# A change to a kernel

A Trainium2 kernel in Tile. Each change is traced through the code before it is run; then its result is given, and at the end why.

## The inputs

From the reference program:

~~~python
D_MODEL = 1024
BATCH = 1
SEQ = 1024
DEPTH = 2
PLE_DIM = 256
EPS = 1e-6
MLA_HEADS = 4
MLA_Q_RANK = 384
MLA_KV_RANK = 256
MLA_NOPE = 128
MLA_ROPE = 64
MLA_V = 128
MLA_WIDTH = MLA_HEADS * MLA_V
ROPE_THETA = 10000.0
Q_BLOCK = 128
GLA_HEADS = 4
GLA_DK = 64
GLA_DV = 128
GLA_WIDTH = GLA_HEADS * GLA_DV
GLA_GATE_RANK = 16
GLA_TAU = 16.0
GLA_CHUNK = 64
D_MIX = MLA_WIDTH + GLA_WIDTH
IN_SPLITS = (
    MLA_Q_RANK,
    MLA_KV_RANK,
    MLA_ROPE,
    MLA_WIDTH,
    GLA_HEADS * GLA_DK,
    GLA_HEADS * GLA_DK,
    GLA_WIDTH,
    GLA_GATE_RANK,
    GLA_GATE_RANK,
    GLA_WIDTH,
)
D_IN = sum(IN_SPLITS)
kernel_name = "hymba_mla_gla_bidir_encoder"
_drawn_inputs = setup_inputs
def setup_inputs(seed: int = 0) -> dict:
    key = jax.random.key(seed)
    ks = jax.random.split(key, 24)
    nrm = lambda k, shape, fan_in: jax.random.normal(k, shape, jnp.float32) * fan_in ** -0.5
    gain = lambda k, shape: 1.0 + 0.02 * jax.random.normal(k, shape, jnp.float32)
    L = DEPTH
    x = jax.random.normal(ks[0], (BATCH, SEQ, D_MODEL), jnp.float32)
    p = jax.random.normal(ks[1], (DEPTH, BATCH, SEQ, PLE_DIM), jnp.float32)
    offs = jax.random.randint(ks[2], (BATCH, 1), 0, 1024, dtype=jnp.int32)
    positions = offs + jnp.arange(SEQ, dtype=jnp.int32)[None, :]
    return {
        "x": x,
        "p": p,
        "positions": positions,
        "ln_mix": gain(ks[3], (L, D_MODEL)),
        "w_in": nrm(ks[4], (L, D_MODEL, D_IN), D_MODEL),
        "mla_q_norm": gain(ks[5], (L, MLA_Q_RANK)),
        "w_uq": nrm(ks[6], (L, MLA_Q_RANK, MLA_HEADS * (MLA_NOPE + MLA_ROPE)), MLA_Q_RANK),
        "mla_kv_norm": gain(ks[7], (L, MLA_KV_RANK)),
        "w_ukv": nrm(ks[8], (L, MLA_KV_RANK, MLA_HEADS * (MLA_NOPE + MLA_V)), MLA_KV_RANK),
        "gla_w_gate_fwd": nrm(ks[9], (L, GLA_GATE_RANK, GLA_HEADS * GLA_DK), GLA_GATE_RANK),
        "gla_b_gate_fwd": 0.1 * jax.random.normal(ks[10], (L, GLA_HEADS * GLA_DK), jnp.float32),
        "gla_w_gate_bwd": nrm(ks[11], (L, GLA_GATE_RANK, GLA_HEADS * GLA_DK), GLA_GATE_RANK),
        "gla_b_gate_bwd": 0.1 * jax.random.normal(ks[12], (L, GLA_HEADS * GLA_DK), jnp.float32),
        "gla_out_norm": gain(ks[13], (L, GLA_DV)),
        "w_out": nrm(ks[14], (L, D_MIX, D_MODEL), D_MIX),
        "ple_norm": gain(ks[15], (L, D_MODEL)),
        "w_ple_gate": nrm(ks[16], (L, D_MODEL, D_MODEL), D_MODEL),
        "w_ple_proj": nrm(ks[17], (L, PLE_DIM, D_MODEL), PLE_DIM),
        "final_norm": gain(ks[18], (D_MODEL,)),
    }
def setup_inputs(seed=0):
    import zlib
    import numpy as np
    out = dict(_drawn_inputs(seed))
    spreads = {}
    factors = {'ln_mix': 2.869,
     'mla_q_norm': 8.0,
     'mla_kv_norm': 8.0,
     'gla_b_gate_fwd': 3.733,
     'gla_b_gate_bwd': 3.884,
     'gla_out_norm': 5.47,
     'ple_norm': 195.749,
     'final_norm': 24.372}
    for name, (base, spread) in spreads.items():
        noise = np.random.default_rng([zlib.crc32(name.encode()), seed]).standard_normal(out[name].shape)
        drawn = base * np.exp(spread * noise) if base else spread * noise
        out[name] = __import__('jax').numpy.asarray(drawn.astype(out[name].dtype))
    for name, factor in factors.items():
        out[name] = (out[name] * factor).astype(out[name].dtype)
    return out
~~~

## The kernel

This version passes the check below.

~~~python
from contextlib import ExitStack
import numpy as np
import concourse.bass as bass
import concourse.tile as tile
from concourse import mybir
from concourse._compat import with_exitstack
from concourse.masks import make_identity
F32 = mybir.dt.float32
F32R = mybir.dt.float32r
I32 = mybir.dt.int32
U32 = mybir.dt.uint32
AF = mybir.ActivationFunctionType
ALU = mybir.AluOpType
AX = mybir.AxisListType
PSUM = bass.MemoryType.PSUM
P = 128
S = 1024
D = 1024
DEPTH = 2
HC = 512
EPS = 1e-6
NH = 4
CH = 64
NCH = S // CH
TAU = 16.0
SCALE = 192.0 ** -0.5
T_SMALL, T_GQ, T_GK, T_GV, T_CKV, T_CQ, T_GG, T_GA = 0, 1, 3, 5, 9, 11, 14, 18
N_IN = 22
TAIL = (slice(0, 736), slice(736, 1024))
KEEP = (4, 5, 6, 7)
V_LN, V_QN, V_KVN, V_ON, V_PN, V_BG, V_LAYER = 0, 8, 11, 13, 14, 22, 26
V_FIN = DEPTH * V_LAYER
V_INV = V_FIN + 8
NV = V_INV + 1
BUFS = (41, 3, 2, 5)
WTAG = "aux"
ORDER = ("K0 R0 Q0 G0+ Z0 V0 K1 S0 Z1 V1 O0 S1 Q1 D0 Z2 G1 G2 P0 O1 S2 C0 Z3 D1 C1 N0 D2 O2 S3 G3 M0 A0 O3 X0 A1 E0 A2 A3+ H0 k0 T0 s0 v0 H2 k1+ s1 k2 b0 H1 k3 s2 y1 b1 H3+ s3 b2 v1 s4 y0 y3 b3 y2 s5 b4 w0 w1+ s6 w2 b5 w3+ s7 w4 b6 w5+ s8 w6 w7 b7",
         "Q0 K0 Z0 V0 S0 Z1 V1 S1 Q1 K1 Z2 G0 O0 S2 G1 Z3 G2+ C0 O1 D0 O2 S3 G3 C1 N0 D1 D2+ O3 M0 X0 A0 A1 E0 A2 k0 y2 H0 A3 T0 s0 v0 H3 k1+ s1 H1 b0 H2 s2 k2 b1 s3 y0 k3+ b2 v1 s4 y3 y1 b3 s5 b4 w0 w1+ s6 w2+ b5 w3 s7 w4 b6 w5+ s8 w6+ w7 b7")
ENG = dict(at="V", qi="V", qb="P", og="P", gate="P", sq="V", kT="A", put="A", o="A", ple="A", hadd="V")
TCKW = {"schedule_with_timeline_sim": True}
@with_exitstack
def hybrid_encoder(ctx: ExitStack, tc: tile.TileContext, xT, pT, pos, vecs, w_in, wq, wk, wv,
                   wz, w_out, w_gate, w_proj, outT, dbg=None):
    nc = tc.nc
    dbg = dbg or {}
    cp = ctx.enter_context(tc.tile_pool(name="const", bufs=1))
    wp = ctx.enter_context(tc.tile_pool(name="wp", bufs=2))
    rp = ctx.enter_context(tc.tile_pool(name="rp", bufs=BUFS[0]))
    sp = ctx.enter_context(tc.tile_pool(name="sp", bufs=BUFS[1]))
    pp = ctx.enter_context(tc.tile_pool(name="pp", bufs=2, space=PSUM))
    def dram(shape, name):
        return tc.dram_tile(shape, F32, name=name)
    ident = cp.tile([P, P], F32, name="ident")
    make_identity(nc, ident)
    ones = cp.tile([P, 1], F32, name="ones")
    nc.vector.memset(ones, 1.0)
    ones_r = cp.tile([P, P], F32R, name="ones_r")
    nc.vector.memset(ones_r.bitcast(F32), 1.0)
    mask = cp.tile([P, 2, CH], F32, name="mask")
    wide = cp.tile([P, P], F32, name="wide")
    for d, sgn in ((0, 1), (1, -1)):
        nc.vector.memset(wide, 1.0)
        nc.gpsimd.affine_select(out=wide, in_=wide, pattern=[[sgn, P]], compare_op=ALU.is_ge,
                                fill=0.0, base=0, channel_multiplier=-sgn)
        for half in (slice(0, CH), slice(CH, P)):
            nc.vector.tensor_copy(mask[half, d], wide[half, half])
    rmask = cp.tile([P, S], mybir.dt.bfloat16, name="rmask")
    nc.gpsimd.memset(rmask, 1.0)
    nc.gpsimd.memset(rmask.rearrange("p (n c) -> p n c", c=CH)[:, :, 0:1], 0.0)
    vec = cp.tile([P, NV], F32, name="vec")
    def bank2(tag="mm"):
        return pp.tile([P, 2, HC], F32, tag=tag, name="ps")
    def on(site):
        return {"P": nc.gpsimd, "V": nc.vector}[ENG[site]]
    def copy(site, dst, src):
        if ENG[site] == "A":
            nc.scalar.activation(dst, src, AF.Copy)
        else:
            nc.vector.tensor_copy(dst, src)
    other = [False]
    first = [True]
    def pick(tag):
        return {"mm": "aux", "aux": "mm"}[tag] if other[0] else tag
    def flat(t):
        return t.rearrange("p a b -> p (a b)")
    def st(shape=(P, S), dt=F32, name="st"):
        return sp.tile(list(shape), dt, tag="st", name=name)
    def mt(dt=F32, name="mt"):
        return rp.tile([P, S], dt, tag="r", name=name)
    def dump(name, ap):
        if name in dbg:
            nc.sync.dma_start(dbg[name], ap)
    def split(hi, lo, src, scale=None):
        if scale is not None:
            nc.scalar.activation(hi, src, AF.Copy, scale=scale)
            nc.vector.scalar_tensor_tensor(lo, src, scale, hi.bitcast(F32), op0=ALU.mult, op1=ALU.subtract)
            return
        nc.scalar.activation(hi, src, AF.Copy)
        nc.vector.tensor_tensor(lo, src, hi.bitcast(F32), op=ALU.subtract)
    def split_gain(hi, lo, src, g):
        nc.scalar.activation(hi, src, AF.Copy, scale=g)
        nc.vector.scalar_tensor_tensor(lo, src, g, hi.bitcast(F32), op0=ALU.mult, op1=ALU.subtract)
    def load_split(src, n, dst=None):
        raw = wp.tile([P, HC], F32, tag="wr", name="wr", bufs=BUFS[2])
        hi, lo = dst or (wp.tile([P, HC], F32R, tag=t, name=t, bufs=BUFS[3]) for t in ("wh", "wl"))
        with tc.high_priority():
            nc.sync.dma_start(raw[:, :n], src)
        nc.scalar.activation(hi[:, :n], raw[:, :n], AF.Copy)
        if first[0]:
            nc.gpsimd.tensor_tensor(lo[:, :n], raw[:, :n], hi[:, :n].bitcast(F32), op=ALU.subtract)
        else:
            nc.scalar.activation(lo[:, :n], raw[:, :n], AF.Copy, scale=-1.0)
            nc.gpsimd.dma_start(lo[:, :n], src, accum_op=ALU.add)
        return hi, lo
    def load_w8(src, keep=False):
        ops = []
        if keep:
            whole = mt(F32R, "kwh"), mt(F32R, "kwl")
        for half in range(2):
            c = slice(half * HC, (half + 1) * HC)
            hi, lo = load_split(src[:, c], HC, [t[:, c] for t in whole] if keep else None)
            ops += [(hi[:, k * P:(k + 1) * P], lo[:, k * P:(k + 1) * P]) for k in range(4)]
        return ops
    def mm3(ps, ws, xs):
        n = len(ws)
        for i, ((wh, wl), (xh, xl)) in enumerate(zip(ws, xs)):
            for j, (a, b) in enumerate(((wh, xh), (wl, xh), (wh, xl))):
                for c in range(2):
                    nc.tensor.matmul(ps[:, c, :], lhsT=a, rhs=b[:, c * HC:(c + 1) * HC],
                                     start=(i == 0 and j == 0), stop=(i == n - 1 and j == 2))
    def rstd(acc, width, n=S, tmp=st, res=mt, col=None):
        if isinstance(acc, tuple):
            mat, parts = ones_r.bitcast(F32), acc
        else:
            mat, parts = ones_r, (tmp(dt=F32R, name="sqh"), tmp(dt=F32R, name="sql"))
            split(parts[0][:, :n], parts[1][:, :n], acc)
        ps = flat(bank2("aux"))
        for c in range(0, n, HC):
            w = slice(c, min(c + HC, n))
            for i, part in enumerate(parts):
                nc.tensor.matmul(ps[:, w], lhsT=mat, rhs=part[:, w], start=(i == 0), stop=(i == len(parts) - 1))
        r = res(name="rstd")
        nb = n // 32
        nc.vector.transpose(r[:, :n], ps[:, :n])
        a = cp.tile([P, 32], F32, tag="nwa", name="nwa", bufs=2)[:, :nb]
        y = cp.tile([P, 32], F32, tag="nwy", name="nwy", bufs=2)[:, :nb]
        t = cp.tile([P, 32], F32, tag="nwt", name="nwt", bufs=2)[:, :nb]
        nc.vector.tensor_scalar(a, r[:, :n].rearrange("p (b i) -> p b i", i=32)[:, :, 0], 0.5 / width, 0.5 * EPS,
                                op0=ALU.mult, op1=ALU.add)
        nc.vector.tensor_scalar(y.bitcast(I32), a.bitcast(I32), 1, None, op0=ALU.arith_shift_right)
        nc.vector.tensor_scalar(y.bitcast(I32), y.bitcast(I32), -1.0, float(0x5F3759DF - 2 ** 22 - 2 ** 31),
                                op0=ALU.mult, op1=ALU.add)
        for _ in range(3):
            nc.vector.tensor_tensor(t, y, y, op=ALU.mult)
            nc.vector.tensor_tensor(t, t, a, op=ALU.mult)
            nc.vector.scalar_tensor_tensor(y, t, -1.5, y, op0=ALU.add, op1=ALU.mult)
        if col is not None:
            for g in range(4):
                nc.vector.tensor_copy(col[g * 32:(g + 1) * 32], y.rearrange("p (b g) -> p g b", g=4)[g * 32:(g + 1) * 32, g])
        nc.vector.transpose(r[:, :n], y.unsqueeze(2).to_broadcast((P, nb, 32)))
        return r
    class SquareSum:
        def __init__(self):
            self.acc = None
        def add(self, t, eng=None):
            if self.acc is None:
                self.acc = mt(name="acc")
                nc.scalar.activation(self.acc, t, AF.Square)
            else:
                q = st(name="sq")
                nc.scalar.activation(q, t, AF.Square)
                (eng or on("sq")).tensor_tensor(self.acc, self.acc, q, op=ALU.add)
    projd = [dram([8, P, S], f"projd{i}") for i in range(DEPTH)]
    h1d = dram([8, P, S], "h1d")
    cosd = dram([32, S], "cosd")
    sind = dram([32, S], "sind")
    def ple_projection(i):
        ops = []
        for k in range(2):
            raw = st(name="praw")
            hi, lo = mt(F32R, name="ph"), mt(F32R, name="pl")
            n = HC if (i, k) == (0, 0) else S
            for c in range(0, S, n):
                with ExitStack() as first:
                    if n == HC:
                        first.enter_context(tc.high_priority())
                    nc.sync.dma_start(raw[:, c:c + n], pT[i, k][:, c:c + n])
                split(hi[:, c:c + n], lo[:, c:c + n], raw[:, c:c + n])
            ops.append((hi, lo))
        for g in range(4):
            hi, lo = load_split(w_proj[i, g], HC)
            for c in range(2):
                ps = bank2()
                mm3(ps, [(hi[:, (k * 2 + c) * P:(k * 2 + c + 1) * P],
                          lo[:, (k * 2 + c) * P:(k * 2 + c + 1) * P]) for k in range(2)], ops)
                o = st(name="po")
                copy("ple", o, flat(ps))
                nc.sync.dma_start(projd[i][g * 2 + c], o)
    def rotary_tables():
        n = S // 4
        work = mt(name="rot")
        kk, ang, *rs = (work[:, i * n:(i + 1) * n] for i in range(4))
        posi = kk.bitcast(I32)
        for b in range(4):
            nc.sync.dma_start(posi[b * 32:(b + 1) * 32], pos[:, b * n:(b + 1) * n].to_broadcast((32, n)))
        nc.vector.tensor_copy(ang, posi)
        nc.vector.tensor_scalar(ang, ang, vec[:, V_INV:V_INV + 1], None, op0=ALU.mult)
        MAGIC = 12582912.0
        TWO_PI = 2.0 * np.pi
        C1 = 6.28125
        C2 = float(np.float32(np.round((TWO_PI - C1) * 2 ** 20) / 2 ** 20))
        C3 = float(np.float32(TWO_PI - C1 - C2))
        for r, dst, quarter in zip(rs, (sind, cosd), (0.0, 0.25)):
            nc.vector.tensor_scalar(kk, ang, 1.0 / TWO_PI, quarter, op0=ALU.mult, op1=ALU.add)
            nc.vector.tensor_scalar(kk, kk, MAGIC, None, op0=ALU.add)
            nc.vector.tensor_scalar(kk, kk, -MAGIC, None, op0=ALU.add)
            nc.vector.scalar_tensor_tensor(r, kk, -C1, ang, op0=ALU.mult, op1=ALU.add)
            nc.vector.scalar_tensor_tensor(r, kk, -C2, r, op0=ALU.mult, op1=ALU.add)
            nc.vector.scalar_tensor_tensor(r, kk, -C3, r, op0=ALU.mult, op1=ALU.add)
            if quarter:
                nc.vector.tensor_scalar(r, r, float(np.pi / 2), None, op0=ALU.add)
            nc.vector.tensor_scalar(r, r, 3.1415925, -3.1415925, op0=ALU.min, op1=ALU.max)
            nc.scalar.activation(r, r, AF.Sin)
            for b in range(4):
                nc.sync.dma_start(dst[:, b * n:(b + 1) * n], r[b * 32:(b + 1) * 32])
    ple_projection(0)
    nc.sync.dma_start(vec, vecs)
    xs = []
    sq = SquareSum()
    for k in range(8):
        raw = mt(name="xraw")
        nc.sync.dma_start(raw, xT[k])
        hi, lo = mt(F32R, "x0h"), mt(F32R, "x0l")
        split_gain(hi, lo, raw, vec[:, V_LN + k:V_LN + k + 1])
        sq.add(raw, nc.gpsimd if k % 2 else nc.vector)
        xs.append((hi, lo))
    for L in range(DEPTH):
        vb = L * V_LAYER
        def gv(off, j):
            return vec[:, vb + off + j:vb + off + j + 1]
        gad = dram([4, P, S], f"gad{L}")
        ygd = dram([4, P, S], f"ygd{L}")
        rc = cp.tile([P, 8], F32, tag="rc", name="rc", bufs=2)
        r_x = rstd(sq.acc, D, col=rc)
        afb = mt(name="afb").rearrange("p (d t c) -> p d t c", d=2, c=CH)
        nc.gpsimd.memset(afb, 0.0)
        wzr = st(name="wzr")[0:32, 0:HC]
        wzt = mt(F32R, name="wzt")[:, 0:HC]
        nc.sync.dma_start(wzr, wz[L])
        nc.scalar.activation(wzt[0:32], wzr, AF.Copy)
        nc.scalar.activation(wzt[32:64], wzr, AF.Copy)
        nc.vector.tensor_tensor(wzt[64:96], wzr, wzt[0:32].bitcast(F32), op=ALU.subtract)
        def in_tile(t, tag="mm"):
            ps = bank2(pick(tag))
            mm3(ps, load_w8(w_in[L, t]), xs)
            return ps
        def in_small():
            ps = in_tile(T_SMALL)
            o = mt(name="small")
            nc.vector.tensor_tensor(o[0:32], flat(ps)[0:32], r_x[0:32], op=ALU.mult)
            lr = mt(F32R, name="lr")
            nc.scalar.activation(lr[0:32], o[0:32], AF.Copy)
            nc.vector.tensor_tensor(lr[32:64], o[0:32], lr[0:32].bitcast(F32), op=ALU.subtract)
            nc.scalar.activation(lr[64:96], o[0:32], AF.Copy)
            nc.vector.tensor_tensor(o[64:128], flat(ps)[64:128], r_x[64:128], op=ALU.mult)
            return o, lr
        def in_qk(t, j, scale, tag="mm"):
            ps = flat(in_tile(t + j, tag))
            pair = (mt(name="gqk0"), mt(name="gqk1"))
            for o, own, other in ((pair[0], slice(0, CH), slice(CH, P)), (pair[1], slice(CH, P), slice(0, CH))):
                nc.vector.scalar_tensor_tensor(o[own], ps[own], scale, r_x[own], op0=ALU.mult, op1=ALU.mult)
                nc.sync.dma_start(o[other], o[own])
            return pair
        def in_v(pair):
            ps = [flat(bank2(tag)).rearrange("p (t c) -> p t c", c=2 * P) for tag in ("mm", "aux")]
            for b in range(4):
                src = w_in[L, T_GV + 2 * pair + b // 2]
                hi, lo = load_split(src[:, (b % 2) * HC:(b % 2 + 1) * HC], HC)
                for k in (2 * b, 2 * b + 1):
                    c = slice((k % 2) * 2 * P, (k % 2 + 1) * 2 * P)
                    for t in range(8):
                        tok = slice(t * P, (t + 1) * P)
                        for n, (x_, w_) in enumerate(((xs[k][0], hi), (xs[k][0], lo), (xs[k][1], hi))):
                            nc.tensor.matmul(ps[t // 4][:, t % 4, :], lhsT=x_[:, tok], rhs=w_[:, c],
                                             start=(k == 0 and n == 0 and t % 2 == 0),
                                             stop=(k == 7 and n == 2 and t % 2 == 1))
            res = []
            for half in range(2):
                v = mt(name="gv").rearrange("p (t c) -> p t c", c=2 * P)
                nc.vector.tensor_tensor(v, ps[half], rc[:, half * 4:half * 4 + 4].unsqueeze(2).to_broadcast((P, 4, 2 * P)),
                                        op=ALU.mult)
                res.append(v)
            return [[res[t // 4][:, t % 4, h * P:(h + 1) * P] for t in range(8)] for h in range(2)]
        def in_gate(t, j, tile=st):
            ps = in_tile(t + j)
            o = tile(name="gate")
            nc.vector.tensor_tensor(o, flat(ps), r_x, op=ALU.mult)
            nc.scalar.activation(o, o, AF.Silu)
            return o
        def in_ga(j):
            nc.sync.dma_start(gad[j], in_gate(T_GA, j))
        def gla_decay(h, q2, k2):
            ps = bank2("aux")
            for c in range(2):
                nc.tensor.matmul(ps[:, c, :], lhsT=wzt[0:96, h * P:(h + 1) * P], rhs=lr[0:96, c * HC:(c + 1) * HC],
                                 start=True, stop=True)
            z, a = mt(name="z"), mt(name="a")
            bg = gv(V_BG, h)
            nc.scalar.activation(z, flat(ps), AF.Identity, bias=bg)
            nc.scalar.activation(a, flat(ps), AF.Abs, bias=bg)
            nc.scalar.activation(a, a, AF.Exp, scale=-1.0)
            nc.scalar.activation(a, a, AF.Ln, bias=1.0)
            nc.vector.scalar_tensor_tensor(z, z, 0.0, a, op0=ALU.min, op1=ALU.subtract)
            b = mt(name="b")
            nc.vector.tensor_tensor_scan(b[0:CH], rmask[0:CH], z[0:CH], 0.0, op0=ALU.mult, op1=ALU.add)
            nc.vector.tensor_tensor_scan(b[CH:P, ::-1], rmask[CH:P], z[CH:P, ::-1], 0.0, op0=ALU.mult, op1=ALU.add)
            b3 = b.rearrange("p (n c) -> p n c", c=CH)
            ref = cp.tile([P, NCH], F32, tag="ref", name="ref", bufs=2)
            last = cp.tile([P, NCH], F32, tag="last", name="last", bufs=2)
            for rows, ri, li in ((slice(0, CH), CH // 2 - 1, CH - 1), (slice(CH, P), CH // 2, 0)):
                nc.vector.tensor_copy(ref[rows], b3[rows, :, ri])
                nc.vector.tensor_copy(last[rows], b3[rows, :, li])
            d = mt(name="d")
            nc.vector.tensor_tensor(d.rearrange("p (n c) -> p n c", c=CH), b3,
                                    ref.unsqueeze(2).to_broadcast((P, NCH, CH)), op=ALU.subtract)
            nc.vector.tensor_tensor(ref, last, ref, op=ALU.subtract)
            nc.scalar.activation(ref, ref, AF.Exp, scale=1.0 / TAU)
            nc.scalar.activation(last, last, AF.Exp, scale=1.0 / TAU)
            beta, alpha = ref, last
            qi = mt(name="qi")
            nc.scalar.activation(qi, d, AF.Exp, scale=1.0 / TAU)
            nc.scalar.activation(d, d, AF.Exp, scale=-1.0 / TAU)
            nc.scalar.activation(b, b, AF.Exp, scale=1.0 / TAU)
            nc.vector.tensor_tensor(d, d, k2, op=ALU.mult)
            nc.vector.tensor_tensor(k2.rearrange("p (n c) -> p n c", c=CH), d.rearrange("p (n c) -> p n c", c=CH),
                                    beta.unsqueeze(2).to_broadcast((P, NCH, CH)), op=ALU.mult)
            on("qi").tensor_tensor(qi, qi, q2, op=ALU.mult)
            on("qb").tensor_tensor(b, b, q2, op=ALU.mult)
            return qi, d, b, k2, alpha
        def gla_state(h, v, dec):
            qi, ki, qb, ks_, alpha = dec
            fp = flat(bank2("aux"))
            for t in range(8):
                nc.tensor.transpose(out=fp[:, t * P:(t + 1) * P], in_=ks_[:, t * P:(t + 1) * P], identity=ident)
            kT = mt(name="kT")
            copy("kT", kT, fp)
            kT = kT.rearrange("p (a b) -> p a b", b=P)
            s0, s1 = (mt(name=n).rearrange("p (n c) -> p n c", c=P) for n in ("s0", "s1"))
            nc.gpsimd.memset(s0[0:CH, 0, :], 0.0)
            nc.gpsimd.memset(s1[CH:P, 7, :], 0.0)
            for half in range(2):
                pu = bank2("aux")
                for j in range(8):
                    c = half * 8 + j
                    rows = slice((c % 2) * CH, (c % 2) * CH + CH)
                    nc.tensor.matmul(pu[:, j % 2, (j // 2) * P:(j // 2 + 1) * P], lhsT=kT[rows, c // 2, :],
                                     rhs=v[c // 2][rows], start=True, stop=True)
                u4 = pu.rearrange("p b (n c) -> p n b c", c=P)
                def put(dst, src):
                    copy("put", dst, src)
                if half == 0:
                    put(s0[0:CH, 1:7, :].rearrange("p (n b) c -> p n b c", b=2), u4[0:CH, 0:3])
                    put(s0[0:CH, 7, :], u4[0:CH, 3, 0, :])
                    put(s1[0:CH, 0, :], u4[0:CH, 3, 1, :])
                    put(s0[CH:P, 0, :], u4[CH:P, 0, 1, :])
                    put(s0[CH:P, 1:7, :].rearrange("p (n b) c -> p n b c", b=2), u4[CH:P, 1:4])
                else:
                    put(s1[CH:P, 1:7, :].rearrange("p (n b) c -> p n b c", b=2), u4[CH:P, 1:4])
                    put(s1[CH:P, 0, :], u4[CH:P, 0, 1, :])
                    put(s0[CH:P, 7, :], u4[CH:P, 0, 0, :])
                    put(s1[0:CH, 1:7, :].rearrange("p (n b) c -> p n b c", b=2), u4[0:CH, 0:3])
                    put(s1[0:CH, 7, :], u4[0:CH, 3, 0, :])
            def state(c):
                return (s0, s1)[c // 8][:, c % 8, :]
            for c in range(1, NCH - 1):
                e = NCH - 1 - c
                for rows, m, n in ((slice(0, CH), c, c + 1), (slice(CH, P), e, e - 1)):
                    nc.vector.scalar_tensor_tensor(state(n)[rows], state(m)[rows], alpha[rows, m:m + 1],
                                                   state(n)[rows], op0=ALU.mult, op1=ALU.add)
            fa = bank2("aux")
            for t in range(8):
                for d in range(2):
                    rows = slice(d * CH, (d + 1) * CH)
                    for b in range(2):
                        c = slice((2 * t + b) * CH, (2 * t + b + 1) * CH)
                        nc.tensor.matmul(fa[b * CH:(b + 1) * CH, d, t * CH:(t + 1) * CH], lhsT=ki[rows, c],
                                         rhs=qi[rows, c], start=True, stop=True)
            nc.vector.copy_predicated(afb, mask.bitcast(U32).unsqueeze(2).to_broadcast((P, 2, 8, CH)),
                                      fa.rearrange("p d (t c) -> p d t c", c=CH))
            at = mt(name="at")[:, :HC]
            on("at").tensor_tensor(at.rearrange("p (t c) -> p t c", c=CH), afb[:, 0], afb[:, 1], op=ALU.add)
            return state, at
        def gla_out(h, v, qb, state, at, gg):
            fo = bank2("aux")
            halves = (slice(0, CH), slice(CH, P))
            for n in range(NCH):
                c = slice(n // 2 * CH, (n // 2 + 1) * CH)
                for w in halves:
                    nc.tensor.matmul(fo[w, n % 2, c], lhsT=state(n)[:, w], rhs=qb[:, n * CH:(n + 1) * CH],
                                     start=(n < 2), stop=False)
            for t in range(8):
                c = slice(t * CH, (t + 1) * CH)
                for b, rows in enumerate(halves):
                    for w in halves:
                        nc.tensor.matmul(fo[w, b, c], lhsT=v[t][rows, w], rhs=at[rows, c],
                                         start=False, stop=(t == 7))
            fo = fo.rearrange("p b (t c) -> p b t c", c=CH)
            def spread(t):
                return t.rearrange("p (t b c) -> p b t c", b=2, c=CH)
            o, o2 = mt(name="o"), mt(name="o2")
            copy("o", spread(o), fo)
            nc.scalar.activation(spread(o2), fo, AF.Square)
            r = rstd(o2, P, tmp=mt)
            nc.vector.scalar_tensor_tensor(o, o, gv(V_ON, 0), r, op0=ALU.mult, op1=ALU.mult)
            on("og").tensor_tensor(o, o, gg, op=ALU.mult)
            nc.sync.dma_start(ygd[h], o)
        def latent_tile(t, s2, tile=mt):
            ps = in_tile(t)
            o = tile(name="craw")
            nc.vector.tensor_tensor(o, flat(ps), r_x, op=ALU.mult)
            s2.add(o)
            return o
        def latent_norm(raws, s2, off, width):
            r = rstd(s2.acc, width)
            res = []
            for j, raw in enumerate(raws):
                nc.vector.scalar_tensor_tensor(raw, raw, gv(off, j), r, op0=ALU.mult, op1=ALU.mult)
                hi, lo = mt(F32R, "ch"), mt(F32R, "cl")
                split(hi, lo, raw)
                res.append((hi, lo))
            return res
        small, lr = in_small()
        qk, dec, vals, sa, gg = {}, {}, {}, {}, {}
        raws, sums, lat = {"C": [], "D": []}, {"C": SquareSum(), "D": SquareSum()}, {}
        def step(what, i):
            if what == "Q":
                qk["q", i] = in_qk(T_GQ, i, 64.0 ** -0.5)
            elif what == "K":
                qk["k", i] = in_qk(T_GK, i, 1.0, "mm" if i else "aux")
            elif what == "Z":
                dec[i] = gla_decay(i, qk["q", i // 2][i % 2], qk["k", i // 2][i % 2])
            elif what == "V":
                vals[2 * i], vals[2 * i + 1] = in_v(i)
            elif what == "S":
                sa[i] = gla_state(i, vals[i], dec[i])
            elif what == "O":
                gla_out(i, vals[i], dec[i][2], *sa[i], gg[i])
            elif what == "G":
                gg[i] = in_gate(T_GG, i, mt)
            elif what in "CD":
                raws[what].append(latent_tile((T_CKV if what == "C" else T_CQ) + i, sums[what]))
            elif what == "N":
                lat["C"] = latent_norm(raws["C"], sums["C"], V_KVN, 256)
            elif what == "M":
                lat["D"] = latent_norm(raws["D"], sums["D"], V_QN, 384)
            elif what == "A":
                in_ga(i)
            elif what == "R":
                rotary_tables()
            elif what == "P":
                ple_projection(1)
            elif what == "X":
                q_pairs()
            elif what == "E":
                rotary_key()
            elif what == "H":
                q_head(i)
            elif what == "T":
                rotary_queries()
        def q_tile(j, tag):
            hi, lo = load_split(wq[L, j], 3 * P)
            ps = bank2(pick(tag))
            mm3(ps, [(hi[:, k * P:(k + 1) * P], lo[:, k * P:(k + 1) * P]) for k in range(3)], lat["D"])
            return ps
        xx, ksl, qn, qs = [], [], {}, []
        def q_pairs():
            xx.extend((q_tile(NH, "aux"), q_tile(NH + 1, "aux")))
            cs = mt(name="cos"), mt(name="sin")
            for t, src in zip(cs, (cosd, sind)):
                for b in range(4):
                    nc.sync.dma_start(t[b * 32:(b + 1) * 32], src)
            xx.extend(cs)
        def rotary_key():
            cos, sin = xx[2:]
            t1, t2 = mt(name="t1"), mt(name="t2")
            k1, k2 = slice(64, 96), slice(96, 128)
            nc.vector.tensor_tensor(t1[0:32], small[k1], cos[k1], op=ALU.mult)
            nc.vector.tensor_tensor(t2[0:32], small[k2], sin[k2], op=ALU.mult)
            nc.vector.tensor_tensor(t1[32:64], small[k1], sin[k1], op=ALU.mult)
            nc.vector.tensor_tensor(t2[32:64], small[k2], cos[k2], op=ALU.mult)
            nc.vector.tensor_tensor(t1[0:32], t1[0:32], t2[0:32], op=ALU.subtract)
            nc.vector.tensor_tensor(t1[32:64], t1[32:64], t2[32:64], op=ALU.add)
            ks, kl = mt(F32R, "ks"), mt(F32R, "kl")
            nc.scalar.activation(ks[0:64], t1[0:64], AF.Copy)
            nc.scalar.activation(ks[64:128], t1[0:64], AF.Copy)
            for half in (slice(0, 64), slice(64, 128)):
                nc.vector.tensor_tensor(kl[half], t1[0:64], ks[0:64].bitcast(F32), op=ALU.subtract)
            ksl.extend((ks, kl))
        def q_head(h):
            ps = q_tile(h, "mm")
            qh, ql = mt(F32R, "qh"), mt(F32R, "ql")
            split(qh, ql, flat(ps), SCALE)
            qn[h] = (qh, ql)
        def rotary_queries():
            cos, sin = xx[2:]
            rot = []
            for j in range(2):
                t1, t2 = mt(name="t1"), mt(name="t2")
                nc.vector.tensor_tensor(t1, flat(xx[0]), sin if j else cos, op=ALU.mult)
                nc.vector.tensor_tensor(t2, flat(xx[1]), cos if j else sin, op=ALU.mult)
                nc.vector.tensor_tensor(t1, t1, t2, op=ALU.add if j else ALU.subtract)
                hi, lo = mt(F32R, "rh"), mt(F32R, "rl")
                split(hi, lo, t1, SCALE)
                rot.append((hi, lo))
            qs.extend(mt(F32R, "qs") for h in range(NH))
            for h in range(NH):
                for j in range(2):
                    for part, base in zip(rot[j], (0, 64)):
                        nc.sync.dma_start(qs[h][base + 32 * j:base + 32 * j + 32].bitcast(F32),
                                          part[h * 32:(h + 1) * 32].bitcast(F32))
        ym = {}
        def make_k(h):
            hi, lo = load_split(wk[L, h], 2 * P)
            ps = bank2(pick("mm"))
            mm3(ps, [(hi[:, k * P:(k + 1) * P], lo[:, k * P:(k + 1) * P]) for k in range(2)], lat["C"])
            kh, kll = mt(F32R, "kh"), mt(F32R, "kll")
            split(kh, kll, flat(ps))
            return kh, kll
        def make_v(pair):
            hi, lo = load_split(wv[L, pair], 4 * P)
            ckv = lat["C"]
            vs = []
            for half in range(2):
                ps = flat(bank2(pick("mm"))).rearrange("p (t c) -> p t c", c=2 * P)
                for tt in range(4):
                    t = half * 4 + tt
                    tc_ = slice(t * P, (t + 1) * P)
                    n = 0
                    for k in range(2):
                        kc = slice(k * 2 * P, (k + 1) * 2 * P)
                        for a, b in ((ckv[k][0], hi), (ckv[k][1], hi), (ckv[k][0], lo)):
                            nc.tensor.matmul(ps[:, tt, :], lhsT=a[:, tc_], rhs=b[:, kc],
                                             start=(n == 0), stop=(n == 5))
                            n += 1
                vh, vl = mt(F32R, "vh"), mt(F32R, "vl")
                split(vh, vl, ps.rearrange("p t c -> p (t c)"))
                vs.append((vh, vl))
            return [[[x[:, (t % 4) * 2 * P + j * P:(t % 4) * 2 * P + (j + 1) * P] for x in vs[t // 4]]
                     for t in range(8)] for j in range(2)]
        def score_rows(h, c, b, part):
            (kh, kll), (ks, kl) = kk[h], ksl
            qb = slice((4 * c + b) * P, (4 * c + b + 1) * P)
            qh, ql = (t[:, qb] for t in qn[h])
            qr = qs[h][:, qb]
            ps = bank2("mm" if (h, c) == (0, 0) and b > 1 else "aux")
            for j in range(2):
                kc = slice(j * HC, (j + 1) * HC)
                ops = ((qh, kh), (ql, kh), (qh, kll), (qr, ks), (qr, kl))
                for n, (a, x) in enumerate(ops):
                    nc.tensor.matmul(ps[:, j, :], lhsT=a, rhs=x[:, kc], start=(n == 0), stop=(n == len(ops) - 1))
            top, sums, es = part
            m = top[:, b:b + 1]
            e = mt(name="sc")
            with tc.high_priority():
                nc.vector.tensor_reduce(m, flat(ps), axis=AX.X, op=ALU.max, negate=True)
                nc.scalar.activation(e, flat(ps), AF.Exp, bias=m, accum_out=sums[:, b:b + 1])
            nc.vector.reciprocal(sums[:, b:b + 1], sums[:, b:b + 1])
            nc.gpsimd.tensor_scalar(e, e, sums[:, b:b + 1], None, op0=ALU.mult)
            es.append(e)
        def new_part():
            return (cp.tile([P, 4], F32, tag="top", name="top", bufs=3),
                    cp.tile([P, 4], F32, tag="sums", name="sums", bufs=4), [])
        def turn(part, pc, halves):
            ps = bank2("mm")
            for j in range(2):
                kt = slice((2 * pc + j) * P, (2 * pc + j + 1) * P)
                for b, e in enumerate(part[2]):
                    nc.tensor.transpose(out=ps[:, j, b * P:(b + 1) * P], in_=e[:, kt], identity=ident)
            hi, lo = mt(F32R, "eh"), mt(F32R, "el")
            split(hi, lo, flat(ps))
            halves.append((hi, lo))
        def attend(h, c, part, halves, vv):
            cs = slice(c * HC, (c + 1) * HC)
            if c == 0:
                ym[h] = mt(name="ym")
            po = bank2("mm")
            ops = []
            for pc, (hi, lo) in enumerate(halves):
                for j in range(2):
                    vh, vl = vv[2 * pc + j]
                    w = slice(j * HC, (j + 1) * HC)
                    ops += [(vh, hi[:, w]), (vl, hi[:, w]), (vh, lo[:, w])]
            for n, (a, b) in enumerate(ops):
                nc.tensor.matmul(po[:, 0, :], lhsT=a, rhs=b, start=(n == 0), stop=(n == len(ops) - 1))
            g = st(name="oq")[:, :HC]
            nc.sync.dma_start(g, gad[h, :, cs])
            y = ym[h][:, cs]
            nc.vector.tensor_tensor(y, po[:, 0, :], g, op=ALU.mult)
        def w_part(w, half):
            hi, lo = load_split(w[:, half * HC:(half + 1) * HC], HC)
            return [(hi[:, k * P:(k + 1) * P], lo[:, k * P:(k + 1) * P]) for k in range(4)]
        def out_part(t, half, tag):
            ps = bank2(pick(tag))
            mm3(ps, w_part(w_out[L, t], half), ys[4 * half:4 * half + 4])
            if t in hs:
                old = hs[t]
            else:
                old = st(name="hold")
                nc.sync.dma_start(old, xT[t] if L == 0 else h1d[t])
                hs[t] = mt(name="h")
            nc.vector.tensor_tensor(hs[t], flat(ps), old, op=ALU.add)
            return hs[t]
        hs = {}
        kk, vs, pending = {}, [], {}
        ys = [None] * 8
        for w in ORDER[L].split():
            u = int(w[1])
            other[0] = w.endswith("+")
            h, c = divmod(u, 2)
            if w == "Q0":
                first[0] = False
            if w[0].isupper():
                step(w[0], u)
            elif w[0] == "k":
                kk[u] = make_k(u)
            elif w[0] == "v":
                vs += make_v(u)
            elif w[0] == "s":
                part, halves = new_part(), []
                for b in range(4):
                    if u < 8:
                        score_rows(h, c, b, part)
                    if u:
                        turn(pending[u - 1][0], b, pending[u - 1][1])
                pending[u] = part, halves
            elif w[0] == "b":
                attend(h, c, *pending.pop(u), vs[h])
            elif w[0] == "y":
                raw = st(name="yraw")
                nc.sync.dma_start(raw, ygd[u])
                hi, lo = mt(F32R, "yh"), mt(F32R, "yl")
                split(hi, lo, raw)
                ys[4 + u] = (hi, lo)
            elif w[0] == "w":
                out_part(u, 1, WTAG)
        other[0] = False
        for j in range(4):
            hi, lo = mt(F32R, "yh"), mt(F32R, "yl")
            split(hi, lo, ym[j])
            ys[j] = (hi, lo)
        gh = []
        sq = SquareSum()
        for t in range(8):
            if t not in hs:
                out_part(t, 1, "aux")
            h_ = out_part(t, 0, "mm")
            hi, lo = mt(F32R, "hh"), mt(F32R, "hl")
            split_gain(hi, lo, h_, gv(V_PN, t))
            sq.add(h_)
            gh.append((hi, lo))
        r_h = rstd(sq.acc, D)
        last_layer = L == DEPTH - 1
        if not last_layer:
            xs = []
            sq = SquareSum()
            for t in range(8):
                ps = bank2()
                mm3(ps, load_w8(w_gate[L, t]), gh)
                g = st(name="gt")
                nc.vector.tensor_tensor(g, flat(ps), r_h, op=ALU.mult)
                nc.scalar.activation(g, g, AF.Sigmoid)
                pj = st(name="pj")
                nc.sync.dma_start(pj, projd[L][t])
                on("gate").tensor_tensor(g, g, pj, op=ALU.mult)
                on("hadd").tensor_tensor(hs[t], hs[t], g, op=ALU.add)
                nc.sync.dma_start(h1d[t], hs[t])
                sq.add(hs[t])
                hi, lo = mt(F32R, "xh"), mt(F32R, "xl")
                g1 = vec[:, V_LAYER * (L + 1) + V_LN + t:V_LAYER * (L + 1) + V_LN + t + 1]
                split_gain(hi, lo, hs[t], g1)
                xs.append((hi, lo))
        else:
            kept, later = {}, []
            def finish(t, w, r, o=None):
                hw = hs[t][:, w]
                o = hw if o is None else o[:, :w.stop - w.start]
                nc.vector.scalar_tensor_tensor(o, hw, vec[:, V_FIN + t:V_FIN + t + 1], r, op0=ALU.mult, op1=ALU.mult)
                nc.sync.dma_start(outT[t][:, w], o)
            for w in TAIL:
                n = w.stop - w.start
                k = -(-n // HC)
                m = n // k
                def cut(t):
                    return t.rearrange("p (c m) -> p c m", m=m)
                last_block = w.stop == S
                acc = mt(name="acc")[:, :n]
                todo = [t for t in range(8) if t not in kept] + list(kept)
                for at, t in enumerate(todo):
                    ps = bank2("aux" if at % 2 else "mm")[:, :k, :m]
                    ws = kept[t] if t in kept else load_w8(w_gate[L, t], t in KEEP)
                    if t in KEEP:
                        kept[t] = ws
                    for i in range(8):
                        for j, (a, b) in enumerate(((ws[i][0], gh[i][0]), (ws[i][1], gh[i][0]),
                                                    (ws[i][0], gh[i][1]))):
                            for c in range(k):
                                nc.tensor.matmul(ps[:, c, :], lhsT=a, rhs=cut(b[:, w])[:, c, :],
                                                 start=(i == 0 and j == 0), stop=(i == 7 and j == 2))
                    g = st(name="gt")[:, :n]
                    nc.vector.tensor_tensor(cut(g), ps, cut(r_h[:, w]), op=ALU.mult)
                    nc.scalar.activation(g, g, AF.Sigmoid)
                    pj = mt(name="pj")[:, :n]
                    nc.sync.dma_start(pj, projd[L][t][:, w])
                    nc.vector.tensor_tensor(g, g, pj, op=ALU.mult)
                    hw = hs[t][:, w]
                    nc.vector.tensor_tensor(hw, hw, g, op=ALU.add)
                    if at == 0:
                        nc.scalar.activation(acc, hw, AF.Square)
                    else:
                        nc.scalar.activation(g, hw, AF.Square)
                        if at < 7 or not last_block:
                            nc.vector.tensor_tensor(acc, acc, g, op=ALU.add)
                    if later:
                        finish(*later.pop(0), st(name="fin"))
                if last_block:
                    r = rstd((acc, g), D, n=n)
                    for t in todo:
                        finish(t, w, r[:, :n])
                else:
                    r = rstd(acc, D, n=n)
                    later = [(t, w, r[:, :n]) for t in todo]
def lay_out(x, p, positions, ln_mix, w_in, mla_q_norm, w_uq, mla_kv_norm, w_ukv, gla_w_gate_fwd,
            gla_b_gate_fwd, gla_w_gate_bwd, gla_b_gate_bwd, gla_out_norm, w_out, ple_norm,
            w_ple_gate, w_ple_proj, final_norm):
    A = lambda a: np.asarray(a)
    x, p, w_in, w_uq, w_ukv, w_out = A(x), A(p), A(w_in), A(w_uq), A(w_ukv), A(w_out)
    w_ple_gate, w_ple_proj = A(w_ple_gate), A(w_ple_proj)
    f32 = np.float32
    xT = np.ascontiguousarray(x[0].T).reshape(8, P, S)
    pT = np.ascontiguousarray(p[:, 0].transpose(0, 2, 1)).reshape(DEPTH, 2, P, S)
    pos = A(positions).reshape(1, S).astype(np.int32)
    def tiles(w, n):
        k, c = w.shape[0] // P, w.shape[1] // n
        return w.reshape(k, P, n, c).transpose(2, 1, 0, 3).reshape(n, P, k * c)
    o = np.cumsum([0, 384, 256, 64, 512, 256, 256, 512, 16, 16, 512])
    cols = {n: np.arange(o[i], o[i + 1]) for i, n in enumerate(
        ("cq", "ckv", "kr", "ga", "gq", "gk", "gv", "lf", "lb", "gg"))}
    perm = np.concatenate([cols[n] for n in ("gq", "gk", "gv", "ckv", "cq", "gg", "ga")])
    w_in_t = np.zeros((DEPTH, N_IN, P, 8 * P), f32)
    small = np.zeros((DEPTH, D, P), f32)
    small[:, :, :32] = w_in[:, :, np.concatenate([cols["lf"], cols["lb"]])]
    small[:, :, 64:] = w_in[:, :, cols["kr"]]
    wq_t = np.zeros((DEPTH, NH + 2, P, 3 * P), f32)
    wk_t = np.zeros((DEPTH, NH, P, 2 * P), f32)
    wv_t = np.zeros((DEPTH, 2, P, 4 * P), f32)
    wz = np.zeros((DEPTH, 32, NH * P), f32)
    wo_t = np.zeros((DEPTH, 8, P, 8 * P), f32)
    wg_t = np.zeros((DEPTH, 8, P, 8 * P), f32)
    wp_t = np.zeros((DEPTH, 4, P, 4 * P), f32)
    vecs = np.zeros((P, NV), f32)
    for i in range(DEPTH):
        w_in_t[i, 0:1] = tiles(small[i], 1)
        w_in_t[i, 1:] = tiles(w_in[i][:, perm], N_IN - 1)
        w_in_t[i, T_GV:T_GV + 4] = tiles(w_in[i][:, cols["gv"]], 2).reshape(2, P, 2, 8 * P).transpose(0, 2, 1, 3).reshape(
            4, P, 8 * P)
        u = w_uq[i].reshape(384, NH, 192)
        wq_t[i, :NH] = tiles(np.ascontiguousarray(u[:, :, :P]).reshape(384, NH * P), NH)
        wq_t[i, NH:NH + 1] = tiles(np.ascontiguousarray(u[:, :, P:P + 32]).reshape(384, P), 1)
        wq_t[i, NH + 1:] = tiles(np.ascontiguousarray(u[:, :, P + 32:]).reshape(384, P), 1)
        kv = w_ukv[i].reshape(256, NH, 2 * P)
        wk_t[i] = tiles(np.ascontiguousarray(kv[:, :, :P]).reshape(256, NH * P), NH)
        wv_t[i] = tiles(np.ascontiguousarray(kv[:, :, P:]).reshape(256, NH * P), 2)
        for h in range(NH):
            c = slice(h * CH, (h + 1) * CH)
            wz[i, 0:16, h * P:h * P + CH] = A(gla_w_gate_fwd)[i][:, c]
            wz[i, 16:32, h * P + CH:(h + 1) * P] = A(gla_w_gate_bwd)[i][:, c]
            vecs[0:CH, i * V_LAYER + V_BG + h] = A(gla_b_gate_fwd)[i][c]
            vecs[CH:P, i * V_LAYER + V_BG + h] = A(gla_b_gate_bwd)[i][c]
        wo_t[i] = tiles(w_out[i], 8)
        wg_t[i] = tiles(w_ple_gate[i], 8)
        wp_t[i] = tiles(w_ple_proj[i], 4)
        for off, g in ((V_LN, ln_mix), (V_QN, mla_q_norm), (V_KVN, mla_kv_norm), (V_ON, gla_out_norm),
                       (V_PN, ple_norm)):
            gg = A(g)[i].reshape(-1, P).T
            vecs[:, i * V_LAYER + off:i * V_LAYER + off + gg.shape[1]] = gg
    vecs[:, V_FIN:V_FIN + 8] = A(final_norm).reshape(8, P).T
    inv = (10000.0 ** (-np.arange(32) / 32)).astype(f32)
    vecs[:, V_INV] = np.tile(inv, 4)
    return dict(xT=xT, pT=pT, pos=pos, vecs=vecs, w_in=w_in_t, wq=wq_t, wk=wk_t, wv=wv_t, wz=wz,
                w_out=wo_t, w_gate=wg_t, w_proj=wp_t)
def kernel(**inputs):
    import concourse.bacc as bacc
    from concourse.bass_utils import run_bass_kernel_spmd
    arrays = {f"in_{k}": np.ascontiguousarray(v) for k, v in lay_out(**inputs).items()}
    nc = bacc.Bacc("TRN2", target_bir_lowering=False, num_devices=1)
    args = {k[3:]: nc.dram_tensor(k, v.shape, mybir.dt.from_np(v.dtype), kind="ExternalInput").ap()
            for k, v in arrays.items()}
    out = nc.dram_tensor("out_0", (8, P, S), F32, kind="ExternalOutput").ap()
    with tile.TileContext(nc, **TCKW) as tc:
        hybrid_encoder(tc, **args, outT=out)
    r = run_bass_kernel_spmd(nc, [arrays], core_ids=[0])
    got = r.results[0]["out_0"].reshape(D, S)
    return np.ascontiguousarray(got.T).reshape(1, S, D)
~~~

## The check

Each version is built for the chip and then run in the instruction-level simulator with its race detector on. The run must end, and the outputs must be finite and agree with the reference within bounds. A version can fail by a data race, a semaphore race, a deadlock, NaN or inf, wrong values, a read of memory that it has not written, or a refusal by the build. The simulator fills memory that was never written with NaN and refuses most reads of bytes that still belong to an earlier tile. Tile gives a tile its slot at its first write; tiles of one tag take their slots in the order in which the code first writes them, while other ready work may be reordered; a deadlock over slots is found when the kernel is built.

## Change 1, to the kernel above

~~~diff
--- before.py
+++ after.py
@@ -325,8 +325,9 @@
                                     ref.unsqueeze(2).to_broadcast((P, NCH, CH)), op=ALU.subtract)
             nc.vector.tensor_tensor(ref, last, ref, op=ALU.subtract)
             nc.scalar.activation(ref, ref, AF.Exp, scale=1.0 / TAU)
-            nc.scalar.activation(last, last, AF.Exp, scale=1.0 / TAU)
-            beta, alpha = ref, last
+            beta, alpha = ref, cp.tile([P, NCH], F32, tag="alpha", name="alpha", bufs=2)
+            nc.scalar.activation(alpha[0:CH], last[0:CH], AF.Exp, scale=1.0 / TAU)
+            nc.scalar.activation(alpha[CH:P, ::-1], last[CH:P], AF.Exp, scale=1.0 / TAU)
             qi = mt(name="qi")
             nc.scalar.activation(qi, d, AF.Exp, scale=1.0 / TAU)
             nc.scalar.activation(d, d, AF.Exp, scale=-1.0 / TAU)
@@ -346,8 +347,7 @@
             copy("kT", kT, fp)
             kT = kT.rearrange("p (a b) -> p a b", b=P)
             s0, s1 = (mt(name=n).rearrange("p (n c) -> p n c", c=P) for n in ("s0", "s1"))
-            nc.gpsimd.memset(s0[0:CH, 0, :], 0.0)
-            nc.gpsimd.memset(s1[CH:P, 7, :], 0.0)
+            nc.gpsimd.memset(s0[:, 0, :], 0.0)
             for half in range(2):
                 pu = bank2("aux")
                 for j in range(8):
@@ -358,25 +358,26 @@
                 u4 = pu.rearrange("p b (n c) -> p n b c", c=P)
                 def put(dst, src):
                     copy("put", dst, src)
+                def six(s, rows, step):
+                    return (s[rows, 1:7, :] if step > 0 else s[rows, 6:0:-1, :]).rearrange("p (n b) c -> p n b c", b=2)
+                f, w = slice(0, CH), slice(CH, P)
                 if half == 0:
-                    put(s0[0:CH, 1:7, :].rearrange("p (n b) c -> p n b c", b=2), u4[0:CH, 0:3])
-                    put(s0[0:CH, 7, :], u4[0:CH, 3, 0, :])
-                    put(s1[0:CH, 0, :], u4[0:CH, 3, 1, :])
-                    put(s0[CH:P, 0, :], u4[CH:P, 0, 1, :])
-                    put(s0[CH:P, 1:7, :].rearrange("p (n b) c -> p n b c", b=2), u4[CH:P, 1:4])
+                    put(six(s0, f, 1), u4[f, 0:3])
+                    put(s0[f, 7, :], u4[f, 3, 0, :])
+                    put(s1[f, 0, :], u4[f, 3, 1, :])
+                    put(s1[w, 7, :], u4[w, 0, 1, :])
+                    put(six(s1, w, -1), u4[w, 1:4])
                 else:
-                    put(s1[CH:P, 1:7, :].rearrange("p (n b) c -> p n b c", b=2), u4[CH:P, 1:4])
-                    put(s1[CH:P, 0, :], u4[CH:P, 0, 1, :])
-                    put(s0[CH:P, 7, :], u4[CH:P, 0, 0, :])
-                    put(s1[0:CH, 1:7, :].rearrange("p (n b) c -> p n b c", b=2), u4[0:CH, 0:3])
-                    put(s1[0:CH, 7, :], u4[0:CH, 3, 0, :])
+                    put(six(s0, w, -1), u4[w, 1:4])
+                    put(s0[w, 7, :], u4[w, 0, 1, :])
+                    put(s1[w, 0, :], u4[w, 0, 0, :])
+                    put(six(s1, f, 1), u4[f, 0:3])
+                    put(s1[f, 7, :], u4[f, 3, 0, :])
             def state(c):
                 return (s0, s1)[c // 8][:, c % 8, :]
             for c in range(1, NCH - 1):
-                e = NCH - 1 - c
-                for rows, m, n in ((slice(0, CH), c, c + 1), (slice(CH, P), e, e - 1)):
-                    nc.vector.scalar_tensor_tensor(state(n)[rows], state(m)[rows], alpha[rows, m:m + 1],
-                                                   state(n)[rows], op0=ALU.mult, op1=ALU.add)
+                nc.vector.scalar_tensor_tensor(state(c + 1), state(c), alpha[:, c:c + 1], state(c + 1),
+                                               op0=ALU.mult, op1=ALU.add)
             fa = bank2("aux")
             for t in range(8):
                 for d in range(2):
@@ -393,11 +394,13 @@
         def gla_out(h, v, qb, state, at, gg):
             fo = bank2("aux")
             halves = (slice(0, CH), slice(CH, P))
-            for n in range(NCH):
-                c = slice(n // 2 * CH, (n // 2 + 1) * CH)
-                for w in halves:
-                    nc.tensor.matmul(fo[w, n % 2, c], lhsT=state(n)[:, w], rhs=qb[:, n * CH:(n + 1) * CH],
-                                     start=(n < 2), stop=False)
+            for i in range(NCH):
+                for d, rows in enumerate(halves):
+                    n = (i + 9) % NCH if d else i
+                    c = slice(n // 2 * CH, (n // 2 + 1) * CH)
+                    for w in halves:
+                        nc.tensor.matmul(fo[w, n % 2, c], lhsT=state(NCH - 1 - n if d else n)[rows, w],
+                                         rhs=qb[rows, n * CH:(n + 1) * CH], start=(i == 0), stop=False)
             for t in range(8):
                 c = slice(t * CH, (t + 1) * CH)
                 for b, rows in enumerate(halves):
~~~

### Trace

1. The hunks in order.
- Hunk 1, `gla_decay`: `alpha` becomes a new `cp` tile, tag "alpha", [128, 16] fp32, bufs=2. Two Exp activations fill it, and the backward rows are written through `::-1`.
- Hunk 2, `gla_state`: the two memsets become one, `s0[:, 0, :]`, over all 128 partitions.
- Hunk 3a: backward-row `put`s into `s0`/`s1` go to mirrored slots, with negative steps through `six`.
- Hunk 3b: the state recurrence becomes one 128-partition `scalar_tensor_tensor` per c.
- Hunk 4, `gla_out`: each K=128 matmul splits into two K=64 matmuls, rows 0-63 and 64-127, into the PSUM tile `fo` (2 banks, tag "aux"). Chunk order and `start` change.

2. Is `alpha` written in full and in the right order? Rows 0-63 get alpha[:, c] = exp(last[c]/16). Rows 64-127 get alpha[:, j] = exp(last[15-j]/16). All 128×16 elements are written in `gla_decay` before `gla_state` reads them. `last` is still raw when `ref = last - ref` reads it, as before. The reversed output on ScalarE is new, since the passing code reverses only on VectorE. The Trainium skill does not say whether ScalarE refuses a negative step, so this stays an open risk.

3. Slots of tag "alpha", bufs=2: the write of Z2 needs alpha of Z0 or of Z1 released, and their last readers are S0 and S1. Layer 0 has "Z0 V0 K1 S0 Z1 V1 O0 S1 … Z2 … S2 C0 Z3", and layer 1 has "Z0 V0 S0 Z1 V1 S1 … Z2 … S2 G1 Z3". S0 precedes Z2 and S1 precedes Z3 in both, so no cycle forms. The tile adds 64 B per partition before padding, times two. The SBUF total is not formed here.

4. The backward slots. u4[p, n, b] holds chunk half·8 + 2n + b. The old layout held state(e) = u(e+1) + alpha[e+1]·state(e+1), with state(15) = 0. The new layout needs slot j = old state(15-j), seeded with u(16-j).
- Half 0: `put(s1[w, 7, :], u4[w, 0, 1, :])` puts chunk 1 into slot 15, and 16-15 = 1.
- Half 0: `six(s1, w, -1)` walks s1 indices 6..1, which are slots 14..9, and receives chunks 2..7. Slot 14 needs chunk 2 and slot 9 needs chunk 7.
- Half 1: `six(s0, w, -1)` gives slots 6..1 chunks 10..15. `s0[w, 7]` gets chunk 9, and `s1[w, 0]` (slot 8) gets chunk 8.
- Slot 0 is zeroed on both halves by the memset.
Every slot 0..15 is written on all partitions.

5. The recurrence, `state(c+1) = state(c)·alpha[:, c] + state(c+1)`. At c=1 on backward rows: old state(13) = old state(14)·alpha_old[14] + u(14). The old loop at e=14 had m=14, n=13, the same. At c=7 it crosses from s0[:,7] to s1[:,0], using alpha_old[8]. At c=14: old state(0) from old state(1) with alpha_old[1]. All operands start at partition 0. `gla_out` reads `state(NCH - 1 - n)` for d=1, which is old state(n). The indices agree.

6. The matmul order in `gla_out`, with the bank = n % 2:
- i=0, d=0: n=0, bank 0, columns 0-63, start=True, for both w.
- i=0, d=1: n=9, bank 1, columns 256-319, start=True.
- i=1, d=0: n=1, bank 1, columns 0-63.
- i=1, d=1: n=10, bank 0, columns 320-383.
- i=2, d=0: n=2, bank 0, columns 64-127.
- i=7, d=1: n=0, bank 0, columns 0-63, adds to the forward part.
- i=15: d=0 gives n=15, bank 1. d=1 gives n=8, bank 0.

7. Do the written-bits give the right sums? The Trainium skill, "PSUM — Partial Sum Buffer", states that a first matmul clears the bits of the whole bank on the quadrants it writes. Later ones overwrite where the bit is clear and add where it is set. Each bank gets exactly one start per w half, at i=0, as its first write: bank 0 from d=0 and bank 1 from d=1. Each chunk region then gets one overwrite and one add, then the intra-chunk adds. (i+9)%16 covers all 16 chunks. The arithmetic matches the old K=128 contraction.

8. Row tiles. `lhsT=state(...)[rows, w]` and `rhs=qb[rows, …]` start at partition 0 for d=0 and at partition 64 for d=1, so these are two different row tiles. Within one i they target opposite banks, since n and i+9 differ in parity. Across consecutive i the banks swap. The PE stream is: row 0 into bank 0, row 64 into bank 1 (w=0-63, then w=64-127), then directly row 0 into bank 1 (i=1, w=0-63 and 64-127), row 64 into bank 0, row 0 into bank 0. So the i=0, d=1 writes and the i=1, d=0 writes hit bank 1 on the same quadrants from different row tiles, with nothing between them. The same pair repeats at every i boundary, 15 times per head.

9. Is that pair ordered? The same PSUM page states that different row tiles may not access one bank at the same time, that software must synchronise them, and that such writes into one bank and quadrant raise the collision error or give wrong sums. The Trainium skill, "TensorE: Matmul & The Clock Gate", says matmuls start and end in program order, yet those on different row groups run concurrently, a few ns apart. Both matmuls run on TensorE into the single tile `fo`, and two TensorE writes get queue order only. Their inputs can all be ready, so no data wait is certain to separate them. Disjoint columns do not help, because the rule is by bank and quadrant.

10. How the unchanged code treats this. `pu[:, j % 2]` ties bank to row half, `fa[…, d, …]` ties bank d to rows d, and the closing loop writes `fo[w, b, c]` with rows b. In each, one bank receives half-height writes from one row tile only. The old first loop of `gla_out` used the full 128 rows. The new loop is the first place where each bank gets writes from both row halves. Its end adds one more pair: i=15, d=1 writes bank 0 from row 64, and the next matmul, t=0, b=0, writes bank 0 from row 0.

11. Weighing. The state layout, `alpha`, the written-bits and the slots close in steps 3, 4, 5 and 7, so the values would be right if the writes were serial. The negative-step outputs on ScalarE, including the rearrange of a reversed slice, are a possible build refusal that no printed line establishes. The unordered row-tile writes into one bank of `fo` are present on every schedule, first at O0 of layer 0, between i=0, d=1 and i=1, d=0 in bank 1. The forecast is a PSUM bank conflict reported as a data race.

Verdict before the run: it fails with a data race (chance of passing: 27 in 100).

### Result

The version failed with a data race.

~~~text
PsumBankConflict: PSUM bank conflict (core 0): PE WRITE(ps_1364) and the earlier PE WRITE(ps_1364) both use PSUM bank 7, partitions 0-31, and nothing orders them: the earlier instruction is PE instruction #787 and engine PE is only synchronized with PE instructions through #626. PSUM collision: two Tensor Engine matmuls from different row tiles (stationary operands at SBUF partitions 64 and 0, tiling mode 64x64) write the same PSUM bank quadrant (partitions 0-63 and 0-63) without ordering. The PE array runs different row tiles of one tiling mode concurrently; on trn2 this is NRT error 1004 (PSUM_COLLISION) at 4 or more fp32 columns per matmul and silently wrong sums at 1-2 columns.
Prior Instruction I-1367 :  PE Matmult wait:S[DVE_49]>=90 out=[dt.float32@ps_1364_set+768:[[1024, 64], [1, 64]]] in=[dt.float32@b_693_set+66112:[[1024, 64], [1, 64]], dt.float32@s0_1023_set+66304:[[1024, 64], [1, 64]]] start_tensor_calc=True stop_tensor_calc=False tile_size=(64, 64) tile_position=(64, 0) 
Current Instruction I-1369 :  PE Matmult out=[dt.float32@ps_1364_set+512:[[1024, 64], [1, 64]]] in=[dt.float32@b_693_set+64:[[1024, 64], [1, 64]], dt.float32@s0_1023_set+128:[[1024, 64], [1, 64]]] start_tensor_calc=False stop_tensor_calc=False tile_size=(64, 64) tile_position=(0, 0) 
~~~

## Trying a fix

Steps 8 and 9 found it: I-1367 (n=9, `ps_1364_set+768`, row 64) and I-1369 (n=1, `+512`, row 0) meet in bank 7, partitions 0-63. Each row half needs its own banks; a second `aux` tile supplies them, also curing step 10's closing pair.

~~~diff
--- before.py
+++ after.py
@@ -393,25 +393,26 @@
             return state, at
         def gla_out(h, v, qb, state, at, gg):
-            fo = bank2("aux")
+            fo, fb = bank2("aux"), bank2("aux")
             halves = (slice(0, CH), slice(CH, P))
             for i in range(NCH):
                 for d, rows in enumerate(halves):
-                    n = (i + 9) % NCH if d else i
+                    n = NCH - 1 - i if d else i
                     c = slice(n // 2 * CH, (n // 2 + 1) * CH)
                     for w in halves:
-                        nc.tensor.matmul(fo[w, n % 2, c], lhsT=state(NCH - 1 - n if d else n)[rows, w],
-                                         rhs=qb[rows, n * CH:(n + 1) * CH], start=(i == 0), stop=False)
+                        nc.tensor.matmul((fo, fb)[d][w, n % 2, c], lhsT=state(i)[rows, w],
+                                         rhs=qb[rows, n * CH:(n + 1) * CH], start=(i < 2), stop=(i == NCH - 1))
             for t in range(8):
                 c = slice(t * CH, (t + 1) * CH)
                 for b, rows in enumerate(halves):
                     for w in halves:
-                        nc.tensor.matmul(fo[w, b, c], lhsT=v[t][rows, w], rhs=at[rows, c],
+                        nc.tensor.matmul((fo, fb)[b][w, b, c], lhsT=v[t][rows, w], rhs=at[rows, c],
                                          start=False, stop=(t == 7))
-            fo = fo.rearrange("p b (t c) -> p b t c", c=CH)
+            fo, fb = (x.rearrange("p b (t c) -> p b t c", c=CH) for x in (fo, fb))
             def spread(t):
                 return t.rearrange("p (t b c) -> p b t c", b=2, c=CH)
             o, o2 = mt(name="o"), mt(name="o2")
             copy("o", spread(o), fo)
-            nc.scalar.activation(spread(o2), fo, AF.Square)
+            nc.vector.tensor_tensor(spread(o), spread(o), fb, op=ALU.add)
+            nc.scalar.activation(o2, o, AF.Square)
             r = rstd(o2, P, tmp=mt)
             nc.vector.scalar_tensor_tensor(o, o, gv(V_ON, 0), r, op0=ALU.mult, op1=ALU.mult)
~~~

`fo` now takes rows 0-63 only and `fb` rows 64-127 only, the closing loop included. With n = 15 - i both tiles start each bank at i=0 or 1, and every column is overwritten once before any add. PSUM stays at eight banks, but `gla_out` holds both `aux` slots. It needs no third until `rstd`, after both are read, so a slot deadlock is unlikely. Values past O0 are the remaining risk. Chance of passing: 87 in 100.

The patched version passed the check.

The run confirms the build, the absence of reported races and the values in the simulator; the patched version was not run on a chip. The patch cures the fault: no bank of `fo` or `fb` is written from both row halves. It keeps the mirrored slots and the single recurrence. It gives up summing both directions in PSUM, holds both `aux` slots in `gla_out` and adds a VectorE add. The reversed order of n was not tested alone.

## Why change 1 failed

The rule comes from the message and from the Trainium skill, "PSUM — Partial Sum Buffer", which agree: two matmuls from different row tiles of one tiling mode must not write one bank and quadrant unordered. Different columns give no protection.

Before the change, the first loop of `gla_out` contracted over all 128 rows and its closing loop tied bank b to rows b.

A chip would be harmed too: at 64 columns per matmul, both sources give error 1004 (not run).

The trace in hindsight. Steps 8 and 9 decided it and hold: step 8 named the pair of matmuls, step 9 supplied the rule. The doubts of steps 2, 3 and 11, negative-step outputs on ScalarE and SBUF space for `alpha`, are settled for the build and the simulator, since the patched version keeps both and passes. It also keeps the mirrored slots and the single recurrence, which supports steps 4 and 5 in the simulator only. The accumulation order of step 7 was not run to the end, because the patched version replaces it. The message names no layer or head, so O0 of layer 0 in step 11 is likely, not shown.

To carry over. When a change splits a 128-row matmul into matmuls whose operands start at different partitions, list row tile, bank and quadrant for the matmuls across loop trips, not only within one trip. A bank quadrant written from two row tiles of one tiling mode with nothing that orders the writes can collide, even on disjoint columns.
